# A change to a kernel

A Trainium2 kernel in Tile. Each change is traced through the code before it is run; then its result is given, and at the end why.

## The inputs

From the reference program:

~~~python
D_MODEL = 1024
BATCH = 1
SEQ = 256
DEPTH = 1
ATT_HEADS = 8
ATT_HEAD_DIM = 128
ATT_WIDTH = ATT_HEADS * ATT_HEAD_DIM
MOBA_BLOCK = 256
MOBA_TOPK = 3
Q_CHUNK = 128
ROPE_THETA = 500000.0
ROPE_DIM = ATT_HEAD_DIM // 4
GDN_HEADS = 8
GDN_KDIM = 128
GDN_VDIM = 128
GDN_KWIDTH = GDN_HEADS * GDN_KDIM
GDN_VWIDTH = GDN_HEADS * GDN_VDIM
CONV_WIDTH = 4
GDN_CHUNK = 64
EPS = 1e-6
NEG = -1e30
IN_SPLITS = [ATT_WIDTH, ATT_WIDTH, ATT_WIDTH, ATT_WIDTH,
             GDN_KWIDTH, GDN_KWIDTH, GDN_VWIDTH, GDN_VWIDTH,
             GDN_HEADS, GDN_HEADS,
             D_MODEL, D_MODEL]
IN_COLS = int(sum(IN_SPLITS))
IN_OFFSETS = [int(o) for o in np.cumsum(IN_SPLITS)[:-1]]
PLE_DIM = 256
MLA_HEADS = 8
MLA_NOPE_DIM = 64
MLA_ROPE_DIM = 32
MLA_V_DIM = 64
Q_LORA_RANK = 384
KV_LORA_RANK = 256
SB_HEADS = 8
SB_HEAD_DIM = 64
MLA_WIDTH = MLA_HEADS * MLA_V_DIM
SB_WIDTH = SB_HEADS * SB_HEAD_DIM
MIX_WIDTH = MLA_WIDTH + SB_WIDTH
ROPE_THETA_2 = 10000.0
Q_BLOCK = 128
def setup_inputs(seed=0):
    out = dict(first_inputs(seed))
    for name, value in second_inputs(seed + 1).items():
        if name != "x":
            out[name + "_2"] = value
    return out
def setup_inputs(seed=0):
    import zlib
    import numpy as np
    out = dict(_drawn_inputs(seed))
    spreads = {}
    factors = {'b_router_2': 2.797, 'b_gu_2': 8.0, 'b_dn_2': 8.0, 'g_ple_2': 22.497}
    for name, (base, spread) in spreads.items():
        noise = np.random.default_rng([zlib.crc32(name.encode()), seed]).standard_normal(out[name].shape)
        drawn = base * np.exp(spread * noise) if base else spread * noise
        out[name] = __import__('jax').numpy.asarray(drawn.astype(out[name].dtype))
    for name, factor in factors.items():
        out[name] = (out[name] * factor).astype(out[name].dtype)
    return out
~~~

## The kernel

This version passes the check below. Parts that the changes do not touch are left out, as marked.

~~~python
from contextlib import ExitStack
import concourse.bass as bass
import concourse.tile as tile
from concourse import mybir
from concourse._compat import with_exitstack
F32 = mybir.dt.float32
F32R = mybir.dt.float32r
I32 = mybir.dt.int32
U32 = mybir.dt.uint32
AF = mybir.ActivationFunctionType
ALU = mybir.AluOpType
AX = mybir.AxisListType
P = 128
S = 256
D = 1024
# ... lines 16 to 18 left out
def _consts():
# ... lines 20 to 32 left out
    for s in LEVELS:
        even = np.array([j for j in range(P) if (j // s) % 2 == 0])[None, :]
        lv.append((r // s == even // s + 1))
# ... lines 36 to 38 left out
    ang = np.arange(S, dtype=np.float32)[:, None] * inv[None, :].astype(np.float32)
# ... lines 40 to 46 left out
    off, at = {}, 0
# ... lines 48 to 54 left out
def tile_net(ctx: ExitStack, tc: tile.TileContext, a: dict, dbg=None):
    nc = tc.nc
    V, A, G, T, SY = nc.vector, nc.scalar, nc.gpsimd, nc.tensor, nc.sync
    dbg = dbg or {}
    cst = ctx.enter_context(tc.tile_pool(name="cst", bufs=1))
    st = ctx.enter_context(tc.tile_pool(name="st", bufs=1))
    sm = ctx.enter_context(tc.tile_pool(name="sm", bufs=4))
    hres = cst.tile([P, 2, D], F32, name="hres")
    xsrc = a["x"][0].rearrange("(t p) d -> p t d", p=P)
    SY.dma_start(hres[:, 0], xsrc[:, 0])
    C0 = P + 16
    Ci = cst.tile([P, C0], F32, name="Ci")
    SY.dma_start(Ci, a["const"][:, 0:C0])
# ... lines 68 to 72 left out
    RAW, HL = 3, 2
    raws = [(st, RAW)]
    count = [0]
    def load(src, kc, n, pool=None):
        if pool is None:
            i = count[0] % sum(n_ for _, n_ in raws)
            count[0] += 1
            pool, nb = raws[0] if i < raws[0][1] else raws[1]
        else:
            pool, nb = pool
        raw = pool.tile([P, 2048], F32, name="raw", bufs=nb)
        SY.dma_start(raw[:, :kc * n].rearrange("p (k n) -> p k n", k=kc), src.rearrange("(k p) n -> p k n", p=P))
        return raw
    def piece(src, kc, n, raw=None):
        if raw is None:
            raw = load(src, kc, n)
        hi = st.tile([P, 2048], F32R, name="whi", bufs=HL)
        lo = st.tile([P, 2048], F32R, name="wlo", bufs=HL)
        m = kc * n
        split(hi[:, :m], lo[:, :m], raw[:, :m])
        v = lambda t: t[:, :m].rearrange("p (k n) -> p k n", k=kc)
        return v(hi), v(lo)
    def proj_rows(pp, w, W, xh, xl, evac):
        pcs = []
        for i in range(4):
            nh, k0 = i // 2, (i % 2) * 4
            src = W[k0 * P:(k0 + 4) * P, nh * 512:(nh + 1) * 512]
            if i < 2:
                hi, lo = piece(src, 4, 512)
                pcs.append([(hi[:, k], lo[:, k]) for k in range(4)])
            else:
                raw = load(src, 4, 512)
                pcs.append([])
                for q in range(2):
                    h_ = w.tile([P, 2, 512], F32R, name="w4")
                    l_ = w.tile([P, 2, 512], F32R, name="w4")
                    split(h_, l_, raw[:, q * 1024:(q + 1) * 1024].rearrange("p (k n) -> p k n", k=2))
                    pcs[-1] += [(h_[:, k], l_[:, k]) for k in range(2)]
        for t in range(2):
            ts = slice(t * P, (t + 1) * P)
            for nh in range(2):
                ps = pp.tile([P, 512], F32, name="pm")
                for k in range(8):
                    hi, lo = pcs[2 * nh + k // 4][k % 4]
                    T.matmul(ps, xh[:, k, ts], hi, start=k == 0, stop=False)
                    T.matmul(ps, xh[:, k, ts], lo, start=False, stop=False)
                    T.matmul(ps, xl[:, k, ts], hi, start=False, stop=k == 7)
                evac(t, nh, ps)
    def proj_tok_g(pp, w, xh, xl, nk, n, evac):
        ps = [pp.tile([P, 512], F32, name="pm") for _ in range(2)]
        step = min(nk, 2048 // n)
        for k0 in range(0, nk, step):
            kc = min(step, nk - k0)
            hi, lo = piece(w[k0 * P:(k0 + kc) * P], kc, n)
            for t in range(2):
                ts = slice(t * P, (t + 1) * P)
                for k in range(kc):
                    first, last = k0 + k == 0, k0 + k == nk - 1
                    T.matmul(ps[t][:, :n], xh[:, k0 + k, ts], hi[:, k], start=first, stop=False)
                    T.matmul(ps[t][:, :n], xh[:, k0 + k, ts], lo[:, k], start=False, stop=False)
                    T.matmul(ps[t][:, :n], xl[:, k0 + k, ts], hi[:, k], start=False, stop=last)
                    yield 3 * n / 2400.0
# ... lines 135 to 140 stand in the diff
            hi, lo = piece(w[k0 * P:(k0 + 4) * P], 4, 512, raw and raw[k0 // 4])
            for b in range(2):
                for j in range(2):
                    ns = slice((2 * b + j) * P, (2 * b + j + 1) * P)
                    o = ps[b][:, j * 256:(j + 1) * 256]
                    for k in range(4):
                        first = k0 + k == 0 and j == 0
                        last = k0 + k == nk - 1 and j == 1
                        T.matmul(o, hi[:, k, ns], xh[:, k0 + k], start=first, stop=False)
                        T.matmul(o, hi[:, k, ns], xl[:, k0 + k], start=False, stop=False)
                        T.matmul(o, lo[:, k, ns], xh[:, k0 + k], start=False, stop=last)
                    yield 1.3
        for b in range(2):
            evac(b, ps[b].rearrange("p (j t) -> p j t", j=2))
# ... lines 155 to 158 left out
    def proj_tok(*x):
        drain(proj_tok_g(*x))
    def proj_T(*x):
        drain(proj_T_g(*x))
    def together(fill, gens, per=2.5):
        gens = list(gens)
        while True:
            alive = []
            for g in gens:
                for r in g:
                    alive.append(g)
# ... lines 170 to 172 left out
            while fill is not None and (t < per or not gens):
# ... lines 174 to 178 left out
                else:
                    gens.append(r)
            if fill is None and not gens:
                return
    class Pool:
        def __init__(self, pool, **bufs):
            self.pool, self.bufs = pool, bufs
        def tile(self, shape, dt, name):
            return self.pool.tile(shape, dt, name=name, bufs=self.bufs[name])
    class Pair:
        def __init__(self, w):
            self.t = [w.tile([P, 4, S], F32R, name="w4") for _ in range(2)]
        def __getitem__(self, key):
            _, c, sl = key if len(key) == 3 else (*key, slice(None))
            return self.t[c // 4][:, c % 4, sl]
        def part(self, c0, n, sl=slice(None)):
            assert c0 // 4 == (c0 + n - 1) // 4
            return self.t[c0 // 4][:, c0 % 4:c0 % 4 + n, sl]
# ... lines 197 to 201 left out
    def rsqrt(ss, n, scale, eps, name):
        t = sm.tile([P, 16], F32, name="rs_t")
        r = sm.tile([P, 16], F32, name=name)
# ... lines 205 to 207 left out
    def transpose(out, in_):
        k = in_.shape[0]
        T.transpose(out, in_, ident[:k, :k])
    def bc(ap, n):
        return ap[:, :, None].broadcast_to([ap.shape[0], ap.shape[1], n])
    def bm(ap, n):
        return ap[:, None, :].broadcast_to([ap.shape[0], n, ap.shape[1]])
    def split(hi, lo, src):
        A.copy(hi, src)
        V.tensor_sub(lo, src, hi.bitcast(F32))
    vT = cst.tile([P, 8 + P], F32, name="vT")
    voff = {"pre_norm_w": 0}
    v0 = cst.tile([8, P], F32, name="vrow0")
    SY.dma_start(v0, a["pre_norm_w"].rearrange("o (c p) -> (o c) p", p=P))
    SY.dma_start(hres[:, 1], xsrc[:, 1])
    def vec(n, i=0):
# ... lines 224 to 231 stand in the diff
            r = rsqrt(ss, 1, 1.0 / D, EPS, "n_r")
            V.tensor_scalar(u, x[:, t], r[:, :1], None, ALU.mult)
            for b in range(2):
                ps = pm.tile([P, 4, P], F32, name="pm")
                for j in range(4):
                    transpose(ps[:, j], u[:, (4 * b + j) * P:(4 * b + j + 1) * P])
                uT = wk.tile([P, 4, P], F32, name="w2")
                V.tensor_tensor(uT, ps, bc(vecs(gname, 4 * b, 4), P), ALU.mult)
                ts = slice(t * P, (t + 1) * P)
                split(xh.part(4 * b, 4, ts), xl.part(4 * b, 4, ts), uT)
    def softmax_T(wk, pm, heads, qT, kT, scale, normalise, res):
        rsum = sm.tile([P, 2, 4], F32, name="sf_r")
        p1 = wk.tile([P, 4, 256], F32, name="w4")
        p0 = wk.tile([P, 4, 256], F32, name="w4")
        for t in range(2):
# ... lines 247 to 249 left out
            ssum = sm.tile([P, 4], F32, name="sf_s")
            mx = sm.tile([P, 4], F32, name="sf_m")
            for b in range(t + 1):
                ps = pm.tile([P, per, kn], F32, name="pm")
# ... lines 254 to 267 left out
        PT = []
        dst = [wk.tile([P, 4, P], F32, name="w2") for _ in range(3)]
        for i, (pr, k0) in enumerate(((p0, 0), (p1, 0), (p1, P))):
            ps = pm.tile([P, 4, P], F32, name="pm")
            for j in range(4):
                transpose(ps[:, j], pr[:, j, k0:k0 + P])
            A.copy(dst[i], ps)
            PT.append(dst[i])
            yield 0.0
        res.append((PT, rsum))
    def rope(wk, dst, src, cos2, sin2, nh):
        t1 = sm.tile([P, 8, 32], F32, name="rp1", bufs=2)[:, :nh]
        t2 = sm.tile([P, 8, 32], F32, name="rp2", bufs=2)[:, :nh]
        V.tensor_tensor(t1, src, bm(cos2, nh), ALU.mult)
# ... lines 282 to 292 stand in the diff
        ps = pm.tile([P, P], F32, name="pm")
        transpose(ps[:, :8], v0)
        V.tensor_copy(vT[:, :8], ps[:, :8])
        xh = Pair(w)
        xl = Pair(w)
        norm_T(w, pm, x, "pre_norm_w", xh, xl)
        SY.dma_start(C, a["const"][:, C0:])
        first = [load(w_in[k0 * P:(k0 + 4) * P, 4096:4608], 4, 512) for k0 in (0, 4)]
        rows = [("conv_w", 96), ("gdn_norm_w", 1), ("g_cq_2", 3), ("g_ckv_2", 2),
                ("g_out_mla_2", 4), ("g_out_sb_2", 4), ("g_attn_2", 8), ("g_ple_2", 8)]
        vr = cst.tile([P, P], F32, name="vrow1")
        at = 0
        for n, k in rows:
            voff[n] = 8 + at
            src = a[n]
            src = src.rearrange("o t (c p) -> (o t c) p", p=P) if n == "conv_w" else src.rearrange("o (c p) -> (o c) p", p=P)
            SY.dma_start(vr[at:at + k], src)
            at += k
        ps = pm.tile([P, P], F32, name="pm")
# ... lines 312 to 319 left out
        def angles():
            posi = sm.tile([P, 2], I32, name="posi", bufs=1)
            SY.dma_start(posi, a["positions_2"].rearrange("o (t p) -> p (o t)", p=P))
            posf = sm.tile([P, 2], F32, name="posf", bufs=1)
            V.tensor_copy(posf, posi)
            ang = sm.tile([P, 2, 16], F32, name="ang", bufs=1)
            kk = sm.tile([P, 2, 16], F32, name="angk", bufs=1)
# ... lines 327 to 348 left out
        SY.dma_start(alog, a["a_log"].broadcast_to([P, 8]))
        SY.dma_start(dtb, a["dt_bias"].broadcast_to([P, 8]))
# ... lines 351 to 356 left out
        def decays():
            hi, lo = piece(w_in[:, 8192:8208], 8, 16)
            ps = pp.tile([16, 256], F32, name="pm")
            for k in range(8):
                T.matmul(ps, hi[:, k], xh[:, k], start=k == 0, stop=False)
                T.matmul(ps, hi[:, k], xl[:, k], start=False, stop=False)
                T.matmul(ps, lo[:, k], xh[:, k], start=False, stop=k == 7)
                yield 0.4
            bt = w.tile([P, 256], F32, name="w1")
            A.copy(bt[:16], ps)
            yield 1.0
            ps = pm.tile([P, 2, 16], F32, name="pm")
# ... lines 369 to 374 left out
            ea = sm.tile([P, 8], F32, name="ea")
            A.activation(ea, alog, AF.Exp)
            sp = sm.tile([P, 2, 8], F32, name="sp")
# ... lines 378 to 383 left out
            ps = pm.tile([P, 4, 8], F32, name="pm")
# ... lines 385 to 387 left out
            Gc = sm.tile([P, 8], F32, name="Gc")
# ... lines 389 to 394 left out
        def conv_half(hh, res):
            for i in range(3):
                cv = w.tile([P, 4, S], F32, name="w4")
                def ev(b, ps, i=i, cv=cv):
                    xpad = wk.tile([P, 2, 260], F32, name="xpad", bufs=2)
                    V.memset(xpad[:, :, 0:3], 0.0)
                    A.copy(xpad[:, :, 3:259], ps)
# ... lines 402 to 409 left out
                    th = w.tile([P, 2, S], F32, name="w2")
# ... lines 411 to 413 left out
                yield from proj_T_g(pp, w_in[:, base:base + 512], xh, xl, 8, ev, first if hh == i == 0 else None)
                res.append(cv)
                if hh == i == 0:
                    yield from decays()
# ... lines 418 to 420 left out
            ps = pm.tile([P, 4, P], F32, name="pm")
# ... lines 422 to 426 left out
        def gdn_half(hh, cq, ck, cv):
            hs = slice(hh * 4, hh * 4 + 4)
            KQ = [w.tile([P, 4, 2, P], F32, name="w4") for _ in range(2)]
            KT = w.tile([P, 4, S], F32, name="w4")
            vb = w.tile([P, 2, 4, P], F32, name="w4")
            kdec = w.tile([P, 4, P], F32, name="w2")
            MT, QK, TT, Ts = [], [], [], []
            for t in range(2):
                ts = slice(t * P, (t + 1) * P)
                dm = w.tile([P, 4, P], F32, name="w2")
                gl = w.tile([P, 4, P], F32, name="w2")
# ... lines 438 to 444 left out
                for nm, src, sc in (("q", cq, P ** -0.5), ("k", ck, None)):
                    dst = tk[nm] = w.tile([P, 4, P], F32, name="w2")
                    ps = four(lambda j, o: transpose(o, src[:, j, ts]))
                    sq = w.tile([P, 4, P], F32, name="w2")
                    A.activation(sq, ps, AF.Square)
                    ss = sm.tile([P, 4], F32, name="l_ss")
# ... lines 451 to 456 left out
                kb = w.tile([P, 4, P], F32, name="w2")
# ... lines 458 to 460 left out
                ps = four(lambda j, o: transpose(o, cv[:, j, ts]))
                V.tensor_tensor(vb[:, t], ps, bc(hbet[:, t, hs], P), ALU.mult)
                yield 0.0
                for src, dst in ((tk["k"], KT[:, :, ts]), (kb, KQ[t][:, :, 0]), (tk["q"], KQ[t][:, :, 1])):
                    ps = four(lambda j, o: transpose(o, src[:, j]))
                    A.copy(dst, ps)
                yield 0.0
                mq = w.tile([P, 4, 2, P], F32, name="w4")
                for b in range(2):
                    ps = pm.tile([P, 2, 2, P], F32, name="pm")
                    for j in range(2):
                        T.matmul(ps[:, j], KT[:, 2 * b + j, ts], KQ[t][:, 2 * b + j], start=True, stop=True)
                    V.tensor_tensor(mq[:, 2 * b:2 * b + 2], ps,
                                    dm[:, 2 * b:2 * b + 2, None, :].broadcast_to([P, 2, 2, P]), ALU.mult)
                MT.append(mq[:, :, 0])
                QK.append(mq[:, :, 1])
                tt = w.tile([P, 4, P], F32, name="w2")
# ... lines 478 to 481 left out
                tn = w.tile([P, 4, P], F32, name="w2")
                A.copy(tn, ps)
                TT.append(tt)
                Ts.append(tn)
                yield 0.0
            for li, s in enumerate(LEVELS):
                ev = [Ts[t].rearrange("p h (b o s) -> p h b o s", o=2, s=s)[:, :, :, 0] for t in range(2)]
                ys, pss = [], []
                for t in range(2):
                    ps = pm.tile([P, 4, 64], F32, name="pm")
                    for j in range(4):
                        T.matmul(ps[:, j], MT[t][:, j], ev[t][:, j], start=True, stop=True)
                    y = w.tile([P, 4, 64], F32, name="w1")
                    V.tensor_tensor(y, ps, bm(cc("levels")[:, li * 64:(li + 1) * 64], 4), ALU.mult)
                    ys.append(y)
# ... lines 497 to 499 left out
                        ps = pm.tile([P, 4, 64], F32, name="pm")
# ... lines 501 to 505 left out
                    ps = pm.tile([P, 4, 64], F32, name="pm")
# ... lines 507 to 510 left out
                for t in range(2):
                    ps = four(lambda j, o: transpose(o, Ts[t][:, j]))
                    tt = w.tile([P, 4, P], F32, name="w2")
                    A.copy(tt, ps)
                    TT[t] = tt
                yield 0.0
            vn = [w.tile([P, 4, P], F32, name="w2") for _ in range(2)]
            st_ = w.tile([P, 4, P], F32, name="w2")
            ps = heads4(lambda j: TT[0][:, j], lambda j: vb[:, 0, j])
            A.copy(vn[0], ps)
            yield 0.0
            ps = heads4(lambda j: kdec[:, j], lambda j: vn[0][:, j])
            A.copy(st_, ps)
            yield 0.0
            o = w.tile([P, 2, 4, P], F32, name="w4")
            ps = heads4(lambda j: QK[0][:, j], lambda j: vn[0][:, j])
            A.copy(o[:, 0], ps)
            ps = heads4(lambda j: KQ[1][:, j, 0], lambda j: st_[:, j])
            R = w.tile([P, 4, P], F32, name="w2")
# ... lines 530 to 534 left out
            A.copy(vn[1], ps)
# ... lines 536 to 541 left out
            oT = w.tile([P, 4, S], F32, name="w4")
            oTb[hh] = oT
            for t in range(2):
                sq = w.tile([P, 4, P], F32, name="w2")
                A.activation(sq, o[:, t], AF.Square)
                ss = sm.tile([P, 4], F32, name="l_ss")
# ... lines 548 to 555 left out
        def attn_proj(hh, tok):
            for i, nm in enumerate("qkv"):
                z = w.tile([P, 2, 4, P], F32, name="w4")
                def ev(t, ps, z=z, nm=nm):
                    p3 = ps.rearrange("p (h d) -> p h d", h=4)
                    A.copy(z[:, t], p3)
# ... lines 562 to 565 left out
                yield from proj_tok_g(pp, w_in[:, base:base + 512], xh, xl, 8, 512, ev)
                tok[nm] = z
        def attn_half(hh, tok):
            qk = {}
            for nm in "qk":
                d = w.tile([P, 4, S], F32, name="w4")
                for t in range(2):
                    ps = four(lambda j, o: transpose(o, tok[nm][:, t, j]))
                    A.copy(d[:, :, t * P:(t + 1) * P], ps)
# ... lines 575 to 577 left out
            yield from softmax_T(w, pm, range(4), lambda h: qk["q"][:, h], lambda h: qk["k"][:, h], P ** -0.5, True, res)
            PT, _ = res[0]
            oT = w.tile([P, 4, S], F32, name="w4")
# ... lines 581 to 585 left out
            ps = pm.tile([P, 4, P], F32, name="pm")
# ... lines 587 to 591 left out
        def z_half(base, hh, res):
            sz = w.tile([P, 4, S], F32, name="w4")
            def ev(b, ps):
                th = w.tile([P, 2, S], F32, name="w2")
                A.activation(th, ps, AF.Tanh, scale=0.5)
                V.scalar_tensor_tensor(sz[:, 2 * b:2 * b + 2], th, 1.0, ps, ALU.add, ALU.mult)
            yield from proj_T_g(pp, w_in[:, base + hh * 512:base + hh * 512 + 512], xh, xl, 8, ev)
            res.append(sz)
        def gate_half(br, hh, res):
            gt = w.tile([P, 4, S], F32, name="w4")
# ... lines 602 to 604 left out
            yield from proj_T_g(pp, w_in[:, base:base + 512], xh, xl, 8, ev)
            res.append(gt)
        sza, szb, gates = [], [], []
        def fill():
            c0, c1_, t0, t1 = [], [], {}, {}
            yield from conv_half(0, c0)
            yield gdn_half(0, *c0)
            yield from attn_proj(0, t0)
            yield from conv_half(1, c1_)
            yield gdn_half(1, *c1_)
            yield attn_half(0, t0)
            yield from attn_proj(1, t1)
            yield attn_half(1, t1)
            for hh in range(2):
                yield from z_half(3072, hh, sza)
            for hh in range(2):
                yield from gate_half(0, hh, gates)
            for hh in range(2):
                yield from z_half(7168, hh, szb)
            for hh in range(2):
                yield from gate_half(1, hh, gates)
# ... lines 626 to 629 left out
        mg = [w.tile([P, 4, S], F32, name="w4") for _ in range(2)]
        for br, (sz, wn) in enumerate(((sza, "w_branch_a"), (szb, "w_branch_b"))):
            oh = Pair(w)
            ol = Pair(w)
            for hh in range(2):
                split(oh.part(hh * 4, 4), ol.part(hh * 4, 4), sz[hh])
            for hh in range(2):
# ... lines 637 to 644 left out
                proj_T(pp, a[wn][0][:, hh * 512:hh * 512 + 512], oh, ol, 8, ev)
        mh = Pair(w)
        ml = Pair(w)
        for hh in range(2):
            h_ = mh.part(hh * 4, 4)
            A.activation(h_, mg[hh], AF.Copy, scale=0.5)
            V.scalar_tensor_tensor(ml.part(hh * 4, 4), mg[hh], 0.5, h_.bitcast(F32), ALU.mult, ALU.subtract)
        pnw = w.tile([P, D], F32, name="w4")
        SY.dma_start(pnw, a["post_norm_w"].broadcast_to([P, D]))
        oo = [w.tile([P, D], F32, name="w4") for _ in range(2)]
        ssq = sm.tile([P, 2, 2], F32, name="po_ss")
        def ev(t, nh, ps):
            o = oo[t][:, nh * 512:nh * 512 + 512]
            A.copy(o, ps)
            j = w.tile([P, 512], F32, name="w2")
            A.activation(j, ps, AF.Square, accum_out=ssq[:, t, nh:nh + 1])
            if nh == 0:
                return
            s1 = sm.tile([P, 1], F32, name="po_s1")
            V.tensor_tensor(s1, ssq[:, t, 0:1], ssq[:, t, 1:2], ALU.add)
# ... lines 665 to 690 stand in the diff
        ktok = [w.tile([P, 8, 96], F32, name="w4") for _ in range(2)]
        vm = w.tile([P, 2, 8, 64], F32, name="w4")
        om = w.tile([P, 2, 8, 64], F32, name="w4")
        osb = w.tile([P, 2, 8, 64], F32, name="w4")
        def latent(src, n, c0_, gname):
            for t in range(2):
                ts = slice(t * P, (t + 1) * P)
                if c0_:
                    rope(w, kr[:, t], ckv[:, t, 256:288][:, None, :], c2f[:, t], s2f[:, t], 1)
                    V.tensor_copy(ktok[t][:, :, 64:96], kr[:, t].broadcast_to([P, 8, 32]))
                sq = w.tile([P, 512], F32, name="w2")
                ss = sm.tile([P, 1], F32, name="n_ss")
                A.activation(sq[:, :n], src[:, t, :n], AF.Square, accum_out=ss)
                r = rsqrt(ss, 1, 1.0 / n, EPS, "n_r")
                V.tensor_scalar(sq[:, :n], src[:, t, :n], r[:, :1], None, ALU.mult)
                yield 0.0
                m = n // P
                ps = pm.tile([P, 4, P], F32, name="pm")
                for j in range(m):
                    transpose(ps[:, j], sq[:, j * P:(j + 1) * P])
                uT = w.tile([P, 4, P], F32, name="w2")
                V.tensor_tensor(uT[:, :m], ps[:, :m], bc(vecs(gname, 0, m), P), ALU.mult)
                split(lh.part(c0_, m, ts), ll.part(c0_, m, ts), uT[:, :m])
                yield 0.0
        def lora(g):
            def ev(t, ps):
                p3 = ps.rearrange("p (h d) -> p h d", h=4)
                q3 = qtok[t][:, 4 * g:4 * g + 4]
                A.copy(q3[:, :, 0:64], p3[:, :, 0:64])
                rope(w, q3[:, :, 64:96], p3[:, :, 64:96], c2f[:, t], s2f[:, t], 4)
            yield from proj_tok_g(pp, a["w_uq_2"][0][:, g * 384:(g + 1) * 384], lh, ll, 3, 384, ev)
            def ev2(t, ps):
                p3 = ps.rearrange("p (h d) -> p h d", h=4)
                A.copy(ktok[t][:, 4 * g:4 * g + 4, 0:64], p3[:, :, 0:64])
                A.copy(vm[:, t, 4 * g:4 * g + 4], p3[:, :, 64:128])
            yield from proj_tok_g(pp, a["w_ukv_2"][0][:, g * 512:(g + 1) * 512], View(lh, 4), View(ll, 4), 2, 512, ev2)
        def mla(g):
            qT = w.tile([P, 4, S], F32, name="w4")
            kT = w.tile([P, 4, S], F32, name="w4")
            for src, dst in ((qtok, qT), (ktok, kT)):
                for t in range(2):
                    ps = pm.tile([P, 4, P], F32, name="pm")
                    for j in range(4):
                        transpose(ps[:96, j], src[t][:, 4 * g + j])
                    A.copy(dst[:96, :, t * P:(t + 1) * P], ps[:96])
                yield 0.0
            res = []
            yield from softmax_T(w, pm, range(4), lambda h: qT[:96, h], lambda h: kT[:96, h], 96 ** -0.5, False, res)
            PT, rsum = res[0]
            for t in range(2):
                ps = pm.tile([P, 4, 64], F32, name="pm")
# ... lines 742 to 747 left out
        def stick(g, qsT, ksT, vs):
            sp0 = w.tile([P, 4, S], F32, name="w4")
            sp1 = w.tile([P, 4, P], F32, name="w2")
            ls0 = w.tile([P, 4, S], F32, name="w4")
            ls1 = w.tile([P, 4, P], F32, name="w2")
            parts = []
            for par in range(2):
                rs = slice(64 * par, 64 * par + 64)
                z0 = pm.tile([P, 2, S], F32, name="pm")
                z1 = pm.tile([P, 2, P], F32, name="pm")
# ... lines 758 to 760 left out
                hs = slice(2 * par, 2 * par + 2)
                for z, sp, ls in ((z0, sp0[:, hs], ls0[:, hs]), (z1, sp1[:, hs], ls1[:, hs])):
# ... lines 763 to 765 left out
                    zz = w.tile([P, 2, S], F32, name="w2")[:, :, :z.shape[2]]
                    V.tensor_scalar(zz, z, SC, 0.0, ALU.mult, ALU.min)
                    parts.append((sp, ls, zz))
# ... lines 769 to 777 left out
            for b in range(2):
                ps = pm.tile([P, 2, S], F32, name="pm")
# ... lines 780 to 784 left out
            ps = pm.tile([P, 4, P], F32, name="pm")
            T.matmul(ps, lstr, sp1, start=True, stop=True)
            V.tensor_tensor(ls1, ls1, ps, ALU.subtract)
            A.activation(ls0, ls0, AF.Exp)
            A.activation(ls1, ls1, AF.Exp)
            V.tensor_tensor(ls0[:, :, 0:P], ls0[:, :, 0:P], bm(ustr, 4), ALU.mult)
            V.tensor_tensor(ls1, ls1, bm(ustr, 4), ALU.mult)
            yield 0.0
            for t in range(2):
                ps = pm.tile([P, 4, 64], F32, name="pm")
                for j in range(4):
                    hs = slice((4 * g + j) * 64, (4 * g + j) * 64 + 64)
                    i = 2 * (j % 2) + j // 2
                    T.matmul(ps[:, j], ls0[:, i, t * P:(t + 1) * P], vs[:, 0, hs], start=True, stop=t == 0)
                    if t:
                        T.matmul(ps[:, j], ls1[:, i], vs[:, 1, hs], start=False, stop=True)
# ... lines 801 to 807 stand in the diff
            qsT = w.tile([P, 4, S], F32, name="w4")
            ksT = w.tile([P, 4, S], F32, name="w4")
            vs = w.tile([P, 2, 512], F32, name="w4")
            yield from proj_T_g(pp, w_in2[:, 672:1184], xh, xl, 8, lambda b, ps: A.copy(qsT[:, 2 * b:2 * b + 2], ps))
            yield from lora(0)
            yield mla(0)
            yield from proj_T_g(pp, w_in2[:, 1184:1696], xh, xl, 8, lambda b, ps: A.copy(ksT[:, 2 * b:2 * b + 2], ps))
            yield from lora(1)
            yield mla(1)
# ... lines 817 to 837 stand in the diff
                sf = src[:, t].rearrange("p h d -> p (h d)")
                sq = w.tile([P, 512], F32, name="w2")
                ss = sm.tile([P, 1], F32, name="n_ss")
                A.activation(sq, sf, AF.Square, accum_out=ss)
                r = rsqrt(ss, 1, 1.0 / 512, EPS, "n_r")
                V.tensor_scalar(sq, sf, r[:, :1], None, ALU.mult)
                ps = pm.tile([P, 4, P], F32, name="pm")
                for j in range(4):
                    transpose(ps[:, j], sq[:, j * P:(j + 1) * P])
                uT = w.tile([P, 4, P], F32, name="w2")
# ... lines 848 to 854 stand in the diff
        def ev(t, nh, ps):
            o = hres[:, t, nh * 512:nh * 512 + 512]
            V.tensor_tensor(o, o, ps, ALU.add)
        proj_rows(pp, w, a["w_o_2"][0], mh, ml, ev)
    if "h2" in dbg:
        SY.dma_start(dbg["h2"].rearrange("(t p) d -> p t d", p=P), hres)
        return
    NE = 32
    NJ = 15
    with ExitStack() as c3:
        kp = c3.enter_context(tc.tile_pool(name="kp", bufs=1))
        vm_ = kp.tile([P, 2, NE], F32, name="vm_")
        gate = kp.tile([P, 2, NE], F32, name="gate")
        sel = kp.tile([P, 2, NE], F32, name="sel")
# ... lines 869 to 877 left out
        uh = [keep.tile([P, D], F32R, name="w4") for _ in range(2)]
        ul = [keep.tile([P, D], F32R, name="w4") for _ in range(2)]
# ... lines 880 to 882 left out
        with ExitStack() as c4:
            wk = c4.enter_context(tc.tile_pool(name="wk3", bufs=1))
            pm = c4.enter_context(tc.tile_pool(name="pm3", bufs=4, space=bass.MemoryType.PSUM))
            brt = wk.tile([P, NE], F32, name="brt")
            SY.dma_start(brt, a["b_router_2"].broadcast_to([P, NE]))
            wr = wk.tile([P, 8, NE], F32, name="wr")
            SY.dma_start(wr, a["w_router_2"][0].rearrange("(k p) e -> p k e", p=P))
            gmo = wk.tile([P, D], F32, name="gmo")
            SY.dma_start(gmo, a["g_moe_2"].broadcast_to([P, D]))
# ... lines 892 to 894 left out
            for t in range(2):
                u = wk.tile([P, D], F32, name="u", bufs=2)
                uT = wk.tile([P, 8, P], F32, name="uT", bufs=2)
                ss = sm.tile([P, 1], F32, name="n_ss")
                A.activation(u, hres[:, t], AF.Square, accum_out=ss)
                r = rsqrt(ss, 1, 1.0 / D, EPS, "n_r")
                for b in range(2):
                    hs = slice(b * 512, b * 512 + 512)
                    V.scalar_tensor_tensor(u[:, hs], hres[:, t, hs], r[:, :1], gmo[:, hs], ALU.mult, ALU.mult)
                    ps = pm.tile([P, 4, P], F32, name="pm")
                    for j in range(4):
                        transpose(ps[:, j], u[:, (4 * b + j) * P:(4 * b + j + 1) * P])
                    A.copy(uT[:, 4 * b:4 * b + 4], ps)
                lg = wk.tile([P, NE], F32, name="lg", bufs=2)
                ps = pm.tile([P, NE], F32, name="pm")
# ... lines 910 to 920 left out
                lgs.append(lg)
                us.append(u)
                split(uh[t], ul[t], u)
            ps = pm.tile([P, 3, NE], F32, name="pm")
# ... lines 925 to 943 left out
            for g in range(4):
                br = wk.tile([P, P], F32, name="br", bufs=2)
                SY.dma_start(br, a["b_gu_2"][0].rearrange("e (c p) -> (e c) p", p=P)[g * P:(g + 1) * P])
                ps = pm.tile([P, P], F32, name="pm")
                transpose(ps, br)
                A.copy(bguT[:, g * 8:(g + 1) * 8].rearrange("p e c -> p (e c)"), ps)
# ... lines 950 to 979 left out
        wk = c3.enter_context(tc.tile_pool(name="wk4", bufs=1))
        ph = c3.enter_context(tc.tile_pool(name="ph", bufs=4, space=bass.MemoryType.PSUM))
        pm = c3.enter_context(tc.tile_pool(name="pm4", bufs=4, space=bass.MemoryType.PSUM))
        wgu = a["w_gu_2"].rearrange("o e d f -> (o e d) f")
        wdn = a["w_dn_2"].rearrange("o e d f -> (o e d) f")
        def gather(bs):
# ... lines 986 to 991 left out
            for b in range(4):
                ps = pm.tile([P, 2, 2, 2, 64], F32, name="pm")
                for c_ in range(2):
                    ds_ = slice((2 * b + c_) * P, (2 * b + c_ + 1) * P)
# ... lines 996 to 998 left out
                for i in range(nb):
                    A.copy(xs[:, 2 * b:2 * b + 2, i], ps[:, :, :, i])
# ... lines 1001 to 1003 left out
        def scatter_rows(b):
# ... lines 1005 to 1008 left out
            ps = pm.tile([P, 2, P], F32, name="pm")
# ... lines 1010 to 1012 left out
            A.copy(dgT, ps)
            b["dg"] = dgT
            yield
        def swiglu(hs, bias, b):
            gl = []
            bias = bias()
            for i in range(2):
                ps = pm.tile([P, 8, 64], F32, name="pm")
# ... lines 1021 to 1024 left out
                gl.append(g)
# ... lines 1026 to 1035 left out
            split(act[:, :, 0], act[:, :, 1], g)
            b["act"] = act
        def combine(bs):
            ys, dgs = [b["y"] for b in bs], [b["dg"] for b in bs]
            for t in range(2):
                for nh in range(2):
                    ns = slice(nh * 512, nh * 512 + 512)
                    ps = pm.tile([P, 512], F32, name="pm")
                    for i, (y, dg) in enumerate(zip(ys, dgs)):
                        T.matmul(ps, dg[:, t], y[:, ns], start=i == 0, stop=i == len(ys) - 1)
                    o = hres[:, t, ns]
                    V.tensor_tensor(o, o, ps, ALU.add)
                    yield
        def bias_of(ev):
            br = wk.tile([16, P], F32, name="bre")
            SY.dma_start(br, a["b_gu_2"][0].rearrange("e (c p) -> e c p", p=P)[bass.ds(ev, 1)].rearrange("o c p -> (o c) p"))
            ps = pm.tile([P, 16], F32, name="pm")
# ... lines 1053 to 1056 left out
        def blk(e):
            return dict(v=lambda t: vm_[:, t, e:e + 1], g=lambda t: gate[:, t, e:e + 1], bias=lambda: bguT[:, e],
                        up=lambda k: wgu[e * D + k * P:e * D + (k + 1) * P],
                        down=lambda q: wdn[e * D + 2 * q * P:e * D + (2 * q + 2) * P])
        def dyn(v, g, ev):
            return dict(v=v, g=g, bias=lambda: bias_of(ev), up=lambda k: wgu[bass.ds(ev * D + k * P, P)],
                        down=lambda q: wdn[bass.ds(ev * D + q * 2 * P, 2 * P)])
        def run(blocks, more=None, hook=None):
# ... lines 1065 to 1072 left out
            ready = []
            def nxt():
                if ready:
                    raw, kc, n = ready.pop(0)
                else:
                    src, kc, n = next(order)
                    raw = load(src, kc, n)
                return piece(None, kc, n, raw)
# ... lines 1081 to 1094 left out
            for i in range(nb + 1):
                if i < nb:
                    b = blocks[i]
                    hp = [ph.tile([P, 512], F32, name="ph") for _ in range(4)]
                    for k in range(8):
                        hi, lo = nxt()
                        for n in range(4):
                            ns = slice(n * 512, n * 512 + 512)
                            T.matmul(hp[n], b["xs"][:, k], hi[:, 0, ns], start=k == 0, stop=False)
                            T.matmul(hp[n], b["xs"][:, k], lo[:, 0, ns], start=False, stop=k == 7)
# ... lines 1105 to 1107 left out
                    for g in range(2):
                        hs.append(wk.tile([P, D], F32, name="hs", bufs=2))
                        for n in range(2):
                            A.copy(hs[g][:, n * 512:n * 512 + 512], hp[2 * g + n])
                    chores.append(swiglu(hs, b["bias"], b))
                if i:
# ... lines 1114 to 1117 left out
                    yp = [pm.tile([P, 512], F32, name="pm") for _ in range(2)]
                    for q in range(4):
                        hi, lo = nxt()
                        for k in range(2):
                            aw = b["act"][:, 2 * q + k].rearrange("p l s -> p (l s)")
                            for n in range(2):
                                ns = slice(n * 512, n * 512 + 512)
                                T.matmul(yp[n], aw, hi[:, k, ns], start=q + k == 0, stop=False)
                                T.matmul(yp[n], aw, lo[:, k, ns], start=False, stop=q == 3 and k == 1)
                        chore()
                    b["y"] = wk.tile([P, D], F32, name="y", bufs=2)
                    for n in range(2):
                        A.copy(b["y"][:, n * 512:n * 512 + 512], yp[n])
                    done.append(b)
                if len(done) == 2 or i == nb:
                    chores.append(combine(done))
                    done = []
                if i + 1 < nb:
                    chores.append(scatter_rows(blocks[i + 1]))
                if i % 2 == 0 and i + 2 < nb:
                    chores.append(gather(blocks[i + 2:i + 4]))
                if more and i in more:
                    chores.append(more[i]())
                if hook and i == hook[0]:
# ... lines 1142 to 1148 stand in the diff
        def biases():
            bdn = wk.tile([P, D], F32, name="y", bufs=2)
            SY.dma_start(bdn[:NE], a["b_dn_2"][0])
            gT = wk.tile([P, 2, P], F32, name="dgT", bufs=5)
            ps = pm.tile([P, 2, P], F32, name="pm")
            for t in range(2):
                transpose(ps[:NE, t], gate[:, t])
            V.tensor_copy(gT[:NE], ps[:NE])
            for t in range(2):
                for nh in range(2):
                    ns = slice(nh * 512, nh * 512 + 512)
                    ps = pm.tile([P, 512], F32, name="pm")
# ... lines 1161 to 1167 stand in the diff
            nov = nc.values_load(novi[0:1, 0:1], min_val=0, max_val=NJ)
            with tc.If(nov > 1):
                with tc.For_i(1, nov) as jv:
                    ji = wk.tile([P, 2], I32, name="ji")
                    cur = wk.tile([P, 2, 2], F32, name="cur")
                    oh = wk.tile([P, NE], F32, name="oh")
                    x1 = wk.tile([P, NE], F32, name="x1")
                    bs = wk.tile([P, 2], F32, name="bs")
                    jf = wk.tile([P, 1], F32, name="jf")
                    V.tensor_copy(jf, iota16[:, bass.ds(jv, 1)])
                    V.tensor_scalar(x1, st0, jf, None, ALU.is_le)
                    V.scalar_tensor_tensor(oh, ce, jf, x1, ALU.is_gt, ALU.mult)
                    V.tensor_scalar(x1, st0, jf, -64.0, ALU.subtract, ALU.mult)
                    V.tensor_scalar(x1, x1, 65.0, None, ALU.add)
# ... lines 1182 to 1188 left out
                        V.tensor_reduce(cur[:, 0, t:t + 1], x1, AX.X, ALU.add)
                        V.tensor_tensor(x1, oh, gate[:, t], ALU.mult)
                        V.tensor_reduce(cur[:, 1, t:t + 1], x1, AX.X, ALU.add)
                    V.tensor_scalar(cur[:, 0], cur[:, 0], bs[:, 0:1], None, ALU.subtract)
                    ej = nc.values_load(ji[0:1, 1:2], engines=[mybir.EngineType.SP], min_val=0, max_val=NE - 1)
                    run([dyn(lambda t: cur[:, 0, t:t + 1], lambda t: cur[:, 1, t:t + 1], ej)])
            raws[:] = both
        ev = nc.values_load(eidi[0:1, 0:1], engines=[mybir.EngineType.SP], min_val=0, max_val=NE - 1)
        blocks = [blk(e) for e in range(NE)] + [dyn(lambda t: vo[:, t:t + 1], lambda t: go[:, t:t + 1], ev)]
        run(blocks, {2: biases}, (7, further))
    if "h3" in dbg:
        SY.dma_start(dbg["h3"].rearrange("(t p) d -> p t d", p=P), hres)
        return
# ... lines 1202 to 1213 stand in the diff
            o = hres[:, t, ns]
            sg = wk.tile([P, 512], F32, name="sg", bufs=2)
            A.activation(sg, ps, AF.Sigmoid)
            V.tensor_tensor(sg, sg, pv[:, t, ns], ALU.mult)
            V.tensor_tensor(o, o, sg, ALU.add)
            A.activation(sg, o, AF.Square, accum_out=ssq[:, t, nh:nh + 1])
            if nh == 0:
                return
            s1 = sm.tile([P, 1], F32, name="po_s1")
            V.tensor_tensor(s1, ssq[:, t, 0:1], ssq[:, t, 1:2], ALU.add)
            r = rsqrt(s1, 1, 1.0 / D, EPS, "n_r")
            V.scalar_tensor_tensor(hres[:, t], hres[:, t], r[:, :1], gf, ALU.mult, ALU.mult)
            SY.dma_start(a["out"][0, t * P:(t + 1) * P], hres[:, t])
        proj_rows(pp, w, a["w_ple_gate_2"][0], xh, xl, ev)
_INS = ["x", "pre_norm_w", "w_in", "conv_w", "a_log", "dt_bias", "gdn_norm_w", "w_branch_a", "w_branch_b", "w_out",
        "post_norm_w", "p_2", "positions_2", "w_in_2", "g_attn_2", "g_cq_2", "w_uq_2", "g_ckv_2", "w_ukv_2",
        "g_out_mla_2", "g_out_sb_2", "w_o_2", "g_moe_2", "w_router_2", "b_router_2", "w_gu_2", "b_gu_2", "w_dn_2",
        "b_dn_2", "g_ple_2", "w_ple_gate_2", "w_ple_proj_2", "g_final_2"]
def kernel(**inputs):
    import numpy as np
    import concourse.bacc as bacc
    from concourse.bass_utils import run_bass_kernel_spmd
# ... lines 1236 to 1241 left out
    aps["out"] = nc.dram_tensor("out_0_dram", (1, S, D), F32, kind="ExternalOutput").ap()
# ... lines 1243 to 1246 left out
~~~

## The check

Each version is built for the chip and then run in the instruction-level simulator with its race detector on. The run must end, and the outputs must be finite and agree with the reference within bounds. A version can fail by a data race, a semaphore race, a deadlock, NaN or inf, wrong values, a read of memory that it has not written, or a refusal by the build. The simulator fills memory that was never written with NaN and refuses most reads of bytes that still belong to an earlier tile. Tile gives a tile its slot at its first write; tiles of one tag take their slots in the order in which the code first writes them, while other ready work may be reordered; a deadlock over slots is found when the kernel is built.

## Change 1, to the kernel above

~~~diff
--- before.py
+++ after.py
@@ -135,6 +135,20 @@
         for t in range(2):
             evac(t, ps[t][:, :n])
         yield 0.0
+    def proj_tok_first(pp, w, xh, xl, n, evac, between):
+        step = 2048 // n
+        pcs = [piece(w[k0 * P:min(k0 + step, 8) * P], min(step, 8 - k0), n) for k0 in (0, step)]
+        for t in range(2):
+            ts = slice(t * P, (t + 1) * P)
+            ps = pp.tile([P, 512], F32, name="pm")
+            for k in range(8):
+                hi, lo = (x_[:, k % step] for x_ in pcs[k // step])
+                T.matmul(ps[:, :n], xh[:, k, ts], hi, start=k == 0, stop=False)
+                T.matmul(ps[:, :n], xh[:, k, ts], lo, start=False, stop=False)
+                T.matmul(ps[:, :n], xl[:, k, ts], hi, start=False, stop=k == 7)
+            evac(t, ps[:, :n])
+            if t == 0:
+                between()
     def proj_T_g(pp, w, xh, xl, nk, evac, raw=None):
         ps = [pp.tile([P, 512], F32, name="pm") for _ in range(2)]
         for k0 in range(0, nk, 4):
@@ -224,8 +238,8 @@
         return vT[:, voff[n] + i:voff[n] + i + 1]
     def vecs(n, i, k):
         return vT[:, voff[n] + i:voff[n] + i + k]
-    def norm_T(wk, pm, x, gname, xh, xl):
-        for t in range(2):
+    def norm_T(wk, pm, x, gname, xh, xl, tiles=(0, 1)):
+        for t in tiles:
             ss = sm.tile([P, 1], F32, name="n_ss")
             u = wk.tile([P, D], F32, name="w4")
             A.activation(u, x[:, t], AF.Square, accum_out=ss)
@@ -282,11 +296,12 @@
         V.tensor_tensor(t2[:, :, 0:16], src[:, :, 16:32], bm(sin2[:, 0:16], nh), ALU.mult)
         V.tensor_tensor(t2[:, :, 16:32], src[:, :, 0:16], bm(sin2[:, 16:32], nh), ALU.mult)
         V.tensor_tensor(dst, t1, t2, ALU.add)
+    keep = Pool(ctx.enter_context(tc.tile_pool(name="keep", bufs=1)), w4=4)
     with ExitStack() as c1:
         wk = c1.enter_context(tc.tile_pool(name="wk", bufs=1))
         pp = c1.enter_context(tc.tile_pool(name="pp", bufs=4, space=bass.MemoryType.PSUM))
         pm = c1.enter_context(tc.tile_pool(name="ps", bufs=4, space=bass.MemoryType.PSUM))
-        NB = {"w4": 20, "w2": 13, "w1": 4}
+        NB = {"w4": 16, "w2": 16, "w1": 4}
         w = Pool(wk, **NB)
         w_in = a["w_in"][0]
         x = hres
@@ -665,26 +680,18 @@
             r = rsqrt(s1, 1, 1.0 / D, EPS, "n_r")
             V.scalar_tensor_tensor(oo[t], oo[t], r[:, :1], pnw, ALU.mult, ALU.mult)
             V.tensor_tensor(hres[:, t], hres[:, t], oo[t], ALU.add)
+            if t == 0:
+                norm_T(w, pm, hres, "g_attn_2", xh, xl, (0,))
+        xh = Pair(keep)
+        xl = Pair(keep)
         proj_rows(pp, w, a["w_out"][0], mh, ml, ev)
-    if "b1" in dbg:
-        SY.dma_start(dbg["b1"].rearrange("(t p) d -> p t d", p=P), hres)
-        return
-    keep = Pool(ctx.enter_context(tc.tile_pool(name="keep", bufs=1)), w4=4, pv=1)
-    pv = keep.tile([P, 2, D], F32, name="pv")
-    mh, ml = Pair(keep), Pair(keep)
-    with ExitStack() as c2:
-        wk = c2.enter_context(tc.tile_pool(name="wk2", bufs=1))
-        pp = c2.enter_context(tc.tile_pool(name="pp2", bufs=4, space=bass.MemoryType.PSUM))
-        pm = c2.enter_context(tc.tile_pool(name="ps2", bufs=4, space=bass.MemoryType.PSUM))
-        NB2 = {"w4": 19, "w2": 12}
-        w = Pool(wk, **NB2)
+        if "b1" in dbg:
+            SY.dma_start(dbg["b1"].rearrange("(t p) d -> p t d", p=P), hres)
+            return
         w_in2 = a["w_in_2"][0]
-        xh = Pair(w)
-        xl = Pair(w)
-        norm_T(w, pm, hres, "g_attn_2", xh, xl)
         cq = w.tile([P, 2, 384], F32, name="w4")
         ckv = w.tile([P, 2, 288], F32, name="w4")
-        kr = wk.tile([P, 2, 1, 32], F32, name="kr")
+        kr = sm.tile([P, 2, 1, 32], F32, name="kr", bufs=1)
         lh = Pair(w)
         ll = Pair(w)
         qtok = [w.tile([P, 8, 96], F32, name="w4") for _ in range(2)]
@@ -801,7 +808,8 @@
                 A.copy(osb[:, t, 4 * g:4 * g + 4], ps)
                 yield 0.0
         def fill2():
-            yield from proj_tok_g(pp, w_in2[:, 0:384], xh, xl, 8, 384, lambda t, ps: A.copy(cq[:, t], ps))
+            proj_tok_first(pp, w_in2[:, 0:384], xh, xl, 384, lambda t, ps: A.copy(cq[:, t], ps),
+                           lambda: norm_T(w, pm, hres, "g_attn_2", xh, xl, (1,)))
             yield latent(cq, 384, 0, "g_cq_2")
             yield from proj_tok_g(pp, w_in2[:, 384:672], xh, xl, 8, 288, lambda t, ps: A.copy(ckv[:, t], ps))
             yield latent(ckv, 256, 4, "g_ckv_2")
@@ -817,21 +825,8 @@
             yield from proj_tok_g(pp, w_in2[:, 1696:2208], xh, xl, 8, 512, lambda t, ps: A.copy(vs[:, t], ps))
             yield stick(0, qsT, ksT, vs)
             yield stick(1, qsT, ksT, vs)
-            pt = w.tile([P, 2, 256], F32, name="w2")
-            SY.dma_start(pt, a["p_2"][0, 0].rearrange("(t p) d -> p t d", p=P))
-            pT = w.tile([P, 2, S], F32, name="w2")
-            ps = pm.tile([P, 2, 2, P], F32, name="pm")
-            for t in range(2):
-                for k in range(2):
-                    transpose(ps[:, k, t], pt[:, t, k * P:(k + 1) * P])
-            V.tensor_copy(pT, ps.rearrange("p k t q -> p k (t q)"))
-            qh = w.tile([P, 2, S], F32R, name="w2")
-            ql = w.tile([P, 2, S], F32R, name="w2")
-            split(qh, ql, pT)
-            for nh in range(2):
-                yield from proj_tok_g(pp, a["w_ple_proj_2"][0][:, nh * 512:nh * 512 + 512], qh, ql, 2, 512,
-                                      lambda t, ps, nh=nh: A.copy(pv[:, t, nh * 512:nh * 512 + 512], ps))
         together(fill2(), [])
+        mh, ml = Pair(keep), Pair(keep)
         for t in range(2):
             ts = slice(t * P, (t + 1) * P)
             for src, c0_, gname in ((om, 0, "g_out_mla_2"), (osb, 4, "g_out_sb_2")):
@@ -848,7 +843,8 @@
                 V.tensor_tensor(uT, ps, bc(vecs(gname, 0, 4), P), ALU.mult)
                 split(mh.part(c0_, 4, ts), ml.part(c0_, 4, ts), uT)
     raw2 = ctx.enter_context(tc.tile_pool(name="raw2", bufs=1))
-    raws.append((raw2, 5))
+    raws.append((raw2, 6))
+    count[0] = 0
     with ExitStack() as c2b:
         w = Pool(c2b.enter_context(tc.tile_pool(name="wk2b", bufs=1)), w4=8)
         pp = c2b.enter_context(tc.tile_pool(name="pp2b", bufs=4, space=bass.MemoryType.PSUM))
@@ -1142,7 +1138,7 @@
                     flush()
                     for _ in range(HOLD):
                         src, kc, n = next(order)
-                        ready.append((load(src, kc, n, (raw2, 5)), kc, n))
+                        ready.append((load(src, kc, n, (raw2, 6)), kc, n))
                     hook[1]()
                     count[0] = 0
             flush()
@@ -1161,7 +1157,7 @@
                     T.matmul(ps, gT[:NE, t], bdn[:NE, ns], start=True, stop=True)
                     V.tensor_tensor(hres[:, t, ns], hres[:, t, ns], ps, ALU.add)
                     yield
-        HOLD = 5
+        HOLD = 6
         def further():
             both = raws[:]
             raws[:] = both[:1]
@@ -1202,12 +1198,27 @@
     with ExitStack() as c5:
         wk = c5.enter_context(tc.tile_pool(name="wk5", bufs=1))
         pm = pp = c5.enter_context(tc.tile_pool(name="ps5", bufs=8, space=bass.MemoryType.PSUM))
-        w = Pool(wk, w4=13, w2=2)
+        w = Pool(wk, w4=9, w2=5)
         gf = wk.tile([P, D], F32, name="gf")
         SY.dma_start(gf, a["g_final_2"][None, :].broadcast_to([P, D]))
-        xh = Pair(w)
-        xl = Pair(w)
+        xh = Pair(keep)
+        xl = Pair(keep)
+        pv = wk.tile([P, 2, D], F32, name="pv")
+        pt = w.tile([P, 2, 256], F32, name="w2")
+        SY.dma_start(pt, a["p_2"][0, 0].rearrange("(t p) d -> p t d", p=P))
+        ps = pm.tile([P, 2, 2, P], F32, name="pm")
+        for t in range(2):
+            for k in range(2):
+                transpose(ps[:, k, t], pt[:, t, k * P:(k + 1) * P])
+        pT = w.tile([P, 2, S], F32, name="w2")
+        V.tensor_copy(pT, ps.rearrange("p k t q -> p k (t q)"))
+        qh = w.tile([P, 2, S], F32R, name="w2")
+        ql = w.tile([P, 2, S], F32R, name="w2")
+        split(qh, ql, pT)
         norm_T(w, pm, hres, "g_ple_2", xh, xl)
+        for nh in range(2):
+            proj_tok(pp, a["w_ple_proj_2"][0][:, nh * 512:nh * 512 + 512], qh, ql, 2, 512,
+                     lambda t, ps, nh=nh: A.copy(pv[:, t, nh * 512:nh * 512 + 512], ps))
         ssq = sm.tile([P, 2, 2], F32, name="po_ss")
         def ev(t, nh, ps):
             ns = slice(nh * 512, nh * 512 + 512)
~~~

### Trace

1. The hunks, in order.
- `proj_tok_first` is new: two `whi`/`wlo` pieces, one `pp` bank per t, and a callback.
- `norm_T` takes a `tiles` argument.
- `keep` opens before `c1` (w4=4, no `pv`). `NB` goes from 20/13/4 to 16/16/4.
- The `w_out` evacuation calls `norm_T` for tile 0 into `Pair(keep)`. The pools of `c2` go, and `kr` moves to `sm`.
- `fill2` starts with `proj_tok_first`. The `p_2` block leaves, and `mh, ml` now come after it, from `keep`.
- `raw2` goes from 5 to 6, `count[0] = 0` is added, and `HOLD` becomes 6.
- `c5` takes w4=9 and w2=5, gets `xh`, `xl` from `keep`, and hosts `pv` and the `p_2` projection.

2. `proj_tok_first` with n=384: step = 2048//384 = 5. The pieces cover rows 0:640 (kc=5, 1920 columns) and 640:1024 (kc=min(5,3)=3, 1152 columns). Both fit the 2048-wide `raw`. k=0 reads piece 0 index 0, k=4 index 4, k=5 piece 1 index 0, k=7 index 2. Two pieces are held at once and HL=2. The callback asks for no `whi`, so the t=1 matmuls can finish and free both slots. Closed.

3. PSUM flags there: `start=k == 0` opens and `stop=k == 7` closes one group per tile, 384 fp32 columns in a 2 KiB bank. The Trainium skill's PSUM page limits one matmul output to one bank of 512 fp32, and the start clears the bits over that bank. No second group shares the tile, so the sums stand.

4. Does any matmul read `xh` before its half is written? `ev` runs `norm_T(..., (0,))` only after `V.tensor_tensor(hres[:, t], hres[:, t], oo[t], ALU.add)` with t=0 and nh=1, because `if nh == 0: return` precedes it. It fills `part(4 * b, 4, ts)` for b=0,1, tokens 0:128. The t=0 matmuls read `xh[:, k, ts]`, the same tokens. `between()` then writes tokens 128:256 from hres[:, 1], which the t=1 call of `ev` completed in code order, and only then come the t=1 matmuls. `xh = Pair(keep)` is bound before `proj_rows`, and the closure looks it up at call time. The bytes exist.

5. w4 slots across `proj_rows(w_out)`: mh and ml 4, pnw 1, eight w4 tiles from i=2,3, then oo[0], then norm_T's `u`, then oo[1]. That is 4+1+8+1+1+1 = 16, with 16 slots. `mg` (2), `oh`/`ol` (4) and the sz and gate tiles are finished before the pieces of `w_out` need them. Even the last claim meets a free slot, and `u` is released after its transposes.

6. The second layer's w4 in 16 slots: the old 19 held `xh` and `xl` (4), leaving 15 for cq, ckv, lh, ll, qtok, ktok, vm, om, osb, qsT, ksT, vs and the temporaries. Now 16 are left. The extra claimant is `u` in `between()`; it asks after cq's first write and frees itself without any later w4 tile. w2 rises from 12 to 16. This stretch has more room than before.

7. The first layer loses four w4 slots, 20 to 16: does a cycle arise? End of the fill: xh, xl 4, sza 2, szb 2, gates 4, and the oT tiles of both branches 4, giving 16. Mid-fill: during gdn_half(1) at t=0, xh/xl 4, its three conv tiles, vb, KQ[0], KT, mq (7 together), attn_half(0) up to 5 (the v tile, two transposed, p0, p1), and what gdn_half(0) still holds, 1 to 4. That can be 17 to 20 in code order.

8. Is an excess in step 7 a deadlock? A claim such as p0's waits for a slot. The conv tiles are last read by the transposes of gdn_half(1) at t=1, which write PSUM and then w2 tiles, and w2 grew to 16. Those are ready work that can pass the stalled w4 claim. KQ[0] and KT have printed readers close by. So the excess alone makes a stall; a cycle needs a holder whose release sits behind a later w4 claim. The pacing of `together` (lines 170 to 178), several yields and the rest of gdn_half are left out, so no cycle can be shown. This remains the one open risk.

9. Space in `c1`: keep 16 KiB + w4 64 + w2 32 + w1 4 + xpad 2×2080 B = 120.06 KiB, plus kr 256 B in `sm`. The old `c2` stage held keep 24 + 76 + 24 = 124 KiB plus kr with the same outer pools, so the new total lies under one that fitted, as far as the printed tags go. MoE stage: keep −8 KiB, raw2 +8 KiB, kr +256 B. `c5`: 36+10+4+8+4 = 62 KiB against 52+4+4+4 = 64, with keep and raw2 balancing. The total of the MoE stage cannot be formed.

10. `keep` reuse, four slots of 4096 B: xh/xl, then mh/ml (first written after `together`, whose projections are the last readers), then uh/ul after the `w_o_2` matmuls, then `c5`'s xh/xl after the gathers. Each set has only earlier readers to wait for.

11. `raw2`: the hook loads six into (raw2, 6) after `flush()`; `further` uses raws[0] only, so the six stay untouched. Afterwards `nxt` pops them, then count 0..2 goes to `st` and 3..8 to `raw2`, modulo 9. `next(order)` at i=7 has many items left among 33 blocks. The reset after `raws.append` only changes which pool comes first.

12. `c5`: w2 claims run pt, pT, qh, ql, uT(0,0) = 5 slots; uT(0,1) takes pt's, free after four transposes. The w4 claims are two `u` and eight weight tiles over 9 slots, and the first `u` is dead by then. `proj_tok` with nk=2, n=512 has one piece of 1024 columns; `pv[:, t, ...]` is filled for both nh before `ev` reads `pv[:, t, ns]`. The ScalarE copies go from PSUM to SBUF, which the skill's PSUM page permits. Operands are legal.

13. Forecast: the data paths close. The riskiest new access is the half-written `xh` read in `proj_tok_first`, closed by `if t == 0: between()` standing before the t=1 matmuls. The remaining doubt is a slot cycle in the first layer at w4=16, met at the build if at all; the printed lines show a stall there but no cycle. A pass is expected.

Verdict before the run: it passes the check (chance of passing: 70 in 100).

### Result

The version deadlocked.

~~~text
DeadlockException: Deadlock detected!
Tile w4_1633 (needed by I-1853, InstTensorCopy from kernel.py::576) is waiting for a slot of tag 'w4' (without tag= or offset=, a tile's tag is its name) of pool 'wk' (bufs=16); all of that tag's slots are held by w4_1049, w4_1063, w4_1249, w4_1442, w4_1671, w4_1686, w4_1741, w4_1801, w4_668, w4_670, w4_841, w4_88, w4_89, w4_90, w4_91, w4_945.
Tile pm_1926 (needed by I-1927, InstMatmult from kernel.py::270) is waiting for a slot of tag 'pm' (without tag= or offset=, a tile's tag is its name) of pool 'ps' (bufs=4); all of that tag's slots are held by pm_1902, pm_1908, pm_1914, pm_1922.
Tile pm_2086 (needed by I-2094, InstMatmult from kernel.py::131) is waiting for a slot of tag 'pm' (without tag= or offset=, a tile's tag is its name) of pool 'pp' (bufs=4); all of that tag's slots are held by pm_1634, pm_1635, pm_1868, pm_1869.
Tile whi_2278 (needed by I-2280, InstTensorCopy from kernel.py::230) is waiting for a slot of tag 'whi' (without tag= or offset=, a tile's tag is its name) of pool 'st' (bufs=2); all of that tag's slots are held by whi_2090, whi_2182.
Tile raw_2589 (needed by I-2590, InstDMACopy from kernel.py::84) is waiting for a slot of tag 'raw' (without tag= or offset=, a tile's tag is its name) of pool 'st' (bufs=3); all of that tag's slots are held by raw_2276, raw_2381, raw_2489.
If the tiles on a line above must be live at the same time, raise bufs= for their tag or give some of them another tag.
  line 1254, in kernel: with tile.TileContext(nc) as tc:
~~~

## Trying a fix

Step 7 counted the excess; step 8 wrongly left it a stall. Line 576 is `A.copy(z[:, t], p3)` in `attn_proj`: `w4_1633` is a `z` tile. Its unevacuated `pm_1634` and `pm_1635`, likely with the next projection's `pm_1868` and `pm_1869`, fill `pp`; `pm_2086`, `whi_2278` and `raw_2589` wait in turn. All 16 slots are held. `w4_88` to `w4_91` are likely `xh` and `xl`, read until the last gate projection; most of the others likely await later `w4` claims of `gdn_half` and `attn_half`, behind this one. The `NB` line set it off: 20 less 4 leaves 12 beside `xh` and `xl`, where 16 passed. A repair must restore four places. `keep`, open but idle there, has exactly four; 20 slots would cost 16 KiB more.

~~~diff
--- before.py
+++ after.py
@@ -309,6 +309,6 @@
         transpose(ps[:, :8], v0)
         V.tensor_copy(vT[:, :8], ps[:, :8])
-        xh = Pair(w)
-        xl = Pair(w)
+        xh = Pair(keep)
+        xl = Pair(keep)
         norm_T(w, pm, x, "pre_norm_w", xh, xl)
         SY.dma_start(C, a["const"][:, C0:])
~~~

The fill again has 16 `w4` slots beside `xh` and `xl`, as in the passing kernel, and `w2` has 16 instead of 13. No pool grows. The second layer's `xh` and `xl` wait in `keep` for the first layer's projections, which all precede `w_out`. The branch tail now has 16 slots where 20 stood, with releases ahead of later claims. A hidden fault in the second layer, or the 256 B of `kr` in the MoE stage, remains possible. A pass is expected. Chance of passing: 83 in 100.

The patched version passed the check.

The patched version passed, so the slot cycle is cured for the check; it was not run on a chip. The patch gives up no part of the change. One phrase was too strong: "must restore four places". The message proves at least one place missing. A higher `w4` in `NB` is another place to mend, at 4 KiB a slot. Which tiles the other holders are rests partly on left-out lines.

## Why change 1 failed

A `w4` tile takes its slot at its first write, and tiles of one tag are first written in code order. A claim that finds no slot therefore holds back every later claim of its tag, also those that would lead to a release. This rule comes from the check's description.

Before the change, 20 slots let the `z` tiles of `attn_proj` be written while the generators kept theirs. The patched version gives those tiles the same room.

On a chip. The build stops while the instructions are being ordered, so no program exists and nothing reaches a chip.

The trace in hindsight. Step 8 went wrong. Step 7 had already reached "17 to 20 in code order" against 16. Step 8 then let ready work "pass the stalled w4 claim", assuming its PSUM banks would be free. Both generators take `name="pm"` tiles from one pool of four banks: `softmax_T` through `pm.tile([P, per, kn], F32, name="pm")` and `gdn_half` through its own `pm.tile` calls. The message shows softmax waiting for a bank there. If the banks wait on copies into `w4` tiles behind the stalled claim, as is likely, the transposes trusted to release `w4` tiles cannot start. Step 8's clause "which write PSUM and then w2 tiles" was also false for `cv`: its transposes end in `vb[:, t]`, a `w4` tile, which at t=1 already holds its slot.

Step 7 also left out the claimant. `fill` has `yield attn_half(0, t0)` followed by `yield from attn_proj(1, t1)`, whose `z = w.tile([P, 2, 4, P], F32, name="w4")` is one more tile, evacuated only after eight k steps. Counting it would have put a stalled claim ahead of `w4` claims that the two generators still make. Step 8's "KQ[0] and KT have printed readers close by" told too little for `KT`: its last printed readers are the t=1 matmuls, which read it against `KQ[t]`, and `KQ[1]` is a later `w4` claim, so the printed lines did show a holder whose release sits behind one.

Step 9's sum for `c1` still holds in the patched version, which enlarges no pool. Step 10's list for `keep` gains one earlier set, the first layer's `xh` and `xl`. Step 13 repeats step 8's error.

To carry over. When a change lowers `bufs` of a tag and the live count in code order can exceed the slots, check whether the work that frees those slots needs a later claim of that tag, or slots of another tag, such as PSUM banks, whose release waits on such a claim. Include tiles that are created early but first written at a late evacuation.
